# A change to a kernel

A Trainium2 kernel in raw Bass. Each change is traced through the code before it is run; then its result is given, and at the end why.

## The inputs

From the reference program:

~~~python
D_MODEL = 1024
BATCH = 1
SEQ = 256
DEPTH = 2
N_META = 16
N_A_LAYERS = DEPTH // 2
N_B_LAYERS = DEPTH - N_A_LAYERS
POOL_WINDOWS = (2, 4, 8, 16)
POOL_GROUP = D_MODEL // len(POOL_WINDOWS)
SB_HEADS = 16
SB_HEAD_DIM = D_MODEL // SB_HEADS
Q_BLOCK = 128
PEER_HEADS = 8
PEER_N_KEYS = 128
PEER_N_EXPERTS = PEER_N_KEYS * PEER_N_KEYS
PEER_TOPK = 16
PEER_QUERY_DIM = 256
PEER_HALF = PEER_QUERY_DIM // 2
PEER_CHUNK = 16
EPS = 1e-6
DEPTH_2 = 1
MEM_LEN = 256
MOBA_HEADS = 8
MOBA_HEAD_DIM = 64
MOBA_BLOCK = 256
MOBA_TOPK = 3
MOBA_Q_CHUNK = 32
RET_HEADS = 4
RET_QK_DIM = 128
RET_V_DIM = 128
RET_CHUNK = 128
ROPE_BASE = 10000.0
MEM_HEADS = 4
MEM_HEAD_DIM = 128
REL_BUCKETS = 32
REL_MAX_DIST = 2048
D_FF = 2816
CONV_WIDTH = 3
NEG_INF = -1e30
MOBA_W = MOBA_HEADS * MOBA_HEAD_DIM
RET_QK_W = RET_HEADS * RET_QK_DIM
RET_V_W = RET_HEADS * RET_V_DIM
MEM_W = MEM_HEADS * MEM_HEAD_DIM
IN_SPLIT_AT = tuple(int(s) for s in np.cumsum(IN_SIZES)[:-1])
D_IN = int(sum(IN_SIZES))
def setup_inputs(seed=0):
    out = dict(first_inputs(seed))
    for name, value in second_inputs(seed + 1).items():
        if name != "x":
            out[name + "_2"] = value
    return out
def setup_inputs(seed=0):
    import zlib
    import numpy as np
    out = dict(_drawn_inputs(seed))
    spreads = {}
    factors = {'kv_norm': 2.816,
     'k_norm': 5.648,
     'q_norm': 5.212,
     'g_mix_2': 4.879,
     'ret_gn_gain_2': 8.0,
     'g_mem_2': 8.0,
     'g_ffn_2': 14.77,
     'conv_b_2': 15.024,
     'g_final_2': 8.096,
     'rel_bias_2': 3.389}
    for name, (base, spread) in spreads.items():
        noise = np.random.default_rng([zlib.crc32(name.encode()), seed]).standard_normal(out[name].shape)
        drawn = base * np.exp(spread * noise) if base else spread * noise
        out[name] = jnp.asarray(drawn.astype(out[name].dtype))
    for name, factor in factors.items():
        out[name] = (out[name] * factor).astype(out[name].dtype)
    return out
~~~

## The kernel

This version passes the check below. Parts that the changes do not touch are left out, as marked.

~~~python
from contextlib import ExitStack
import numpy as np
import concourse.bass as bass
from concourse import mybir
D = 1024
SEQ = 256
META = 16
LTOK = SEQ + META
DC = D // 128
EPS = 1e-6
NEG = -1e30
EXPERTS = 128 * 128
# ... lines 13 to 17 left out
R = 6
NU = 6
# ... lines 20 to 22 left out
TILES = [(0, 128), (128, 128), (256, META)]
UNITS = [("pool", 2), ("wq", 16), ("keys", 2),
# ... lines 25 to 28 left out
N_UNITS = sum(n for _, n in UNITS)
N_RING = N_UNITS - 6
# ... lines 31 to 33 left out
ORDER = ["pool", "wq"] + FRONT + ["mem_k", "mem_v", "vr", "gr", "va", "qr", "kr", "qa", "ka", "qm",
# ... lines 35 to 38 left out
PLAN_PE = [dict(kv=5, v=7, k=19, q=31, qe=36, kt=38, qt=41, stick=43, o=68, oe=72, f1=76, wq=77, wqe=82, qr=83, sc=85,
                wq2=85, wqe2=90, qr2=91, sc2=93),
           dict(kv=5, v=7, k=12, q=17, qe=22, kt=24, qt=27, stick=29, o=67, oe=71, f1=75, wq=76, wqe=81, qr=82, sc=84,
                wq2=84, wqe2=89, qr2=90, sc2=92)]
PLAN_DVE = [dict(kv=4, xT=6, kd=33, kn=35, qd=38, qn=40, stick=44, o=69, f1=74, topk=87, topk2=107, end=126),
            dict(kv=4, xT=6, kd=18, kn=20, qd=24, qn=26, stick=30, o=68, f1=73, topk=86, topk2=106, end=126)]
PLAN_ACT = [dict(kv=4, v=20, k=32, ks=34, kt=40, q=38, qs=39, qt=42, stick=44, o=69, f1=74, wq=80, wqe=83, sc=86, wq2=88,
                 wqe2=91, sc2=94, topk=87, topk2=107, end=126),
            dict(kv=4, v=13, k=18, ks=19, kt=26, q=24, qs=25, qt=28, stick=30, o=68, f1=73, wq=79, wqe=82, sc=85, wq2=87,
                 wqe2=90, sc2=93, topk=86, topk2=106, end=126)]
# ... lines 49 to 57 stand in the diff
    return (5 * 2 * H * 4 + 6 + 5 * H * 3) / pick_steps(H)
LAG = 2
Y_AT = 3
YR_AT = (4, 5)
# ... lines 62 to 83 left out
def program(nc, xin, metain, units, cols, cst, cs2, poolm, bc_rows, peer_u, peer_v, mem, rel, out):
# ... lines 85 to 93 left out
    with ctx:
# ... lines 95 to 97 left out
        def S(name):
            if name not in sems:
                sems[name] = ctx.enter_context(nc.semaphore(name))
            return sems[name]
        h = sb("h", [128, 3, D])
        hn = sb("hn", [128, 3, D])
        xT = sb("xT", [128, DC, LTOK])
        colc = sb("colc", [128, NCOL])
        cstc = sb("cstc", [128, NCST])
        ss = sb("ss", [128, 32])
        rs = sb("rs", [128, 32])
        zb = sb("zb", [128, 512], bf16)
        bcF = sb("bcF", [128, D])
# ... lines 111 to 120 left out
        A2W = 13840
# ... lines 122 to 126 left out
        wring = sb("wring", [128, R, 1024])
        a1 = sb("a1", [128, A1W])
        ug = a1[:, 0:NU * 1024].rearrange("p (n d) -> p n d", d=1024)
        vg = a1[:, NU * 1024:A1W].rearrange("p (n d) -> p n d", d=1024)
        a2 = sb("a2", [128, A2W])
        late = sb("late", [128, 4096])
# ... lines 133 to 164 left out
        acc = sb("acc", [128, D])
# ... lines 166 to 214 left out
        mrg = [a2[:, 0:1024], spare]
        memx = pw
        up_cv = a2[:, pw_at:pw_at + 1024].rearrange("p (b k t) -> p b k t", b=2, k=2)
        aT = a2[:, pw_at + 1024:pw_at + 1536].rearrange("p (b t) -> p b t", b=2)
        kmT = h[:, 2, :].rearrange("p (j t) -> p j t", t=SEQ)
        vmem = hn[:, 2, :].rearrange("p (t d) -> p t d", t=2)
        keys1 = [h[:, 2, :], hn[:, 2, :]]
        xflat = xT[:, :, :].rearrange("p c t -> p (c t)")
        zs = [[xflat[:, 0:1024], xflat[:, 1024:2048]], [a1[:, 4096 - 1024:4096], a1[:, 11264:12288]],
              [hn[:, 0, :], hn[:, 1, :]]]
        bcL = bcF[:, :]
        ps = ctx.enter_context(nc.psum_tensor("ps", [128, 8, 512], fp32))
# ... lines 227 to 233 left out
        U0, in_dram = {}, []
        for name in ORDER:
            U0[name] = len(in_dram)
            whole, off, n = PARTS[name] if name in PARTS else (name, 0, start_of[name][1])
            in_dram += range(start_of[whole][0] + off, start_of[whole][0] + off + n)
        KEYS0, KEYS1 = start_of["keys"][0], start_of["keysA"][0]
        apart = [k + m for k in (KEYS0, KEYS1, start_of["keysB"][0]) for m in range(2)]
# ... lines 241 to 260 stand in the diff
            AT[tag] = tuple(n_)
            n_ = [a + b for a, b in zip(n_, k)]
        def high(n):
            i = n - SPLIT0
# ... lines 265 to 288 left out
        def _(sp):
            for t, (c0, P) in enumerate(TILES[:2]):
                sp.dma_start(h[:, t, :], xin[c0:c0 + P, :]).then_inc(S("ld_h"), 16)
            sp.dma_start(h[0:META, 2, :], metain).then_inc(S("ld_h"), 16)
            sp.dma_start(poolP.rearrange("p g s t -> p (g s t)"), poolm).then_inc(S("ld_p"), 16)
            sp.dma_start(cstc[:, :], cst).then_inc(S("ld_c"), 16)
            sp.dma_start(colc[:, :], cols).then_inc(S("ld_c"), 16)
            for n in range(N_RING):
                if n == 2:
                    sp.dma_start(bcP, bc_rows[2:3, :].to_broadcast([128, D])).then_inc(S("ld_s"), 16)
                    sp.dma_start(bcF[:, :], bc_rows[0:1, :].to_broadcast([128, D])).then_inc(S("ld_f"), 16)
                    for m in range(2):
                        sp.dma_start(keys0[:, m * 1024:(m + 1) * 1024], units[KEYS0 + m, :, :]).then_inc(S("ld_k"), 16)
                if n == U0["wqA"]:
                    sp.dma_start(early[:, 0:128], cs2[:, CS2["flip"]:CS2["flip"] + 128]).then_inc(S("ld_e"), 16)
                    sp.dma_start(early[:, 128:896], cs2[:, CS2["bucket"]:NCS2]).then_inc(S("ld_e"), 16)
                    sp.dma_start(tsb[0:32, 0:8], rel).then_inc(S("ld_e"), 16)
                if n == SPLIT0 + R + AHEAD:
                    sp.wait_ge(S("w_used"), SPLIT0 + AHEAD)
                    sp.dma_start(late[:, 0:128], cs2[:, 0:128]).then_inc(S("ld_m"), 16)
# ... lines 309 to 322 stand in the diff
                        sp.dma_start(weights(n)[:, 0, :], units[in_dram[n], :, :]).then_inc(S("kept"), 16)
                    continue
                i = ring_no[n]
                if i >= R:
                    sp.wait_ge(S("w_used"), ring_units[i - R] + 1)
                sp.dma_start(wring[:, i % R, :], units[in_dram[n], :, :]).then_inc(S(f"w{i % R}"), 16)
            for t in range(2):
                for a in range(2):
                    sp.wait_ge(S("fin"), 2 * t + a + 1)
                    sp.dma_start(out[t * 128:(t + 1) * 128, half(a)], hn[:, t, half(a)]).then_inc(S("stored"), 16)
            sp.wait_ge(S("stored"), 64)
# ... lines 334 to 346 left out
        def _(g):
            g.memset(zb[:, :], 0.0).then_inc(S("zeroed"), 1)
            g.memset(ss[:, :], 1.0).then_inc(S("zeroed"), 1)
# ... lines 350 to 355 left out
                                     bass.IndirectOffsetOnAxis(ap=eidx[:, t, k:k + 1], axis=0))\
                    .then_inc(S(f"u{n % NU}"), 16)
            def row_v(t, k, n):
                if n >= NV and on_dve(n - NV):
# ... lines 360 to 365 stand in the diff
            for l in range(2):
                for t, base in gathers(l):
                    count = 16 if t == 2 else SLOTS
                    for k in range(count + V_BEHIND):
# ... lines 370 to 376 left out
        def _(pe):
            owed = {}
            def claim(*banks):
                for b in banks:
                    if b in owed:
                        pe.wait_ge(*owed.pop(b))
            def owe(sem, val, *banks):
                for b in banks:
                    owed[b] = (S(sem), val)
            unit_n = [0]
            def unit():
                n = unit_n[0]
                unit_n[0] += 1
                pe.wait_ge(*loaded(n))
                return weights(n)[:, 0, :]
            def used(ins):
                ins.then_inc(S("w_used"), 1)
            def transposes(tag, src, tiles, chunks=DC, tb=6):
                for n, t in enumerate(tiles):
                    P = TILES[t][1]
                    pe.wait_ge(S("x_ready"), AT[tag][2] + n + 1)
# ... lines 398 to 401 left out
                    last.then_inc(S("turned"), 1)
                    owe("turned_out", AT[tag][3] + n + 1, tb, tb + 1)
            def tokens_out(lhs, tiles, chunks, reader, b0=0, first=0, between=None):
                for n, t in enumerate(tiles):
                    claim(b0 + 2 * n, b0 + 2 * n + 1)
                for c in range(chunks):
                    w = unit()
                    for n, t in enumerate(tiles):
# ... lines 410 to 416 left out
                for n, t in enumerate(tiles):
                    owe(reader, first + n + 1, b0 + 2 * n, b0 + 2 * n + 1)
            def cols_out(J, N, reader, banks, first=0, between=None, c0=0, x=xT):
                for j in range(J):
                    w = unit()
                    b = banks[j % len(banks)]
                    claim(b)
# ... lines 424 to 430 left out
            def x_at(c, c0, P):
                return xT[:, c, c0:c0 + P]
            pe.wait_ge(S("zeroed"), 1)
            for _ in range(WARM):
# ... lines 435 to 437 left out
            pe.wait_ge(S("x_ready"), AT["n0"][2] + 3)
            for c in range(DC):
                e = slice(c * 128, (c + 1) * 128)
# ... lines 441 to 457 stand in the diff
                                                    xT[:, 4 * u + 2 * g + c, c0:c0 + P],
                                                    mix_w[u][:, (2 * g + c) * 256:(2 * g + c + 1) * 256],
                                                    start=c == 0, stop=c == 1)
                    if t == 2:
# ... lines 462 to 468 stand in the diff
                    nc.tensor.matmul(ps[0:P, 6 + j, :], zb[:, 0:P], zb[:, :], start=True, stop=False)
            def keep_warm(n, b):
                claim(b)
                for _ in range(n):
                    nc.tensor.matmul(ps[:, b, :], zb[:, 0:128], zb[:, :], start=True, stop=True)
            def turn_half(tag, t, tb, a, ready, done):
                claim(tb + a)
                pe.wait_ge(S("x_ready"), ready)
                for c in range(4):
                    last = nc.tensor.transpose(ps[:, tb + a, c * 128:(c + 1) * 128],
                                               hn[:, t, (4 * a + c) * 128:(4 * a + c + 1) * 128], ident)
                last.then_inc(S("turned"), 1)
                owe("turned_out", AT[tag][3] + done, tb + a)
            def sums_slot(P, k, n, vfill):
# ... lines 483 to 489 left out
                for j in range(2):
                    last = nc.tensor.matmul(ps[0:P, 6 + j, :], diag[:, pe_slots[n] % 4, 0:P],
                                            vg[:, k % NV, j * 512:(j + 1) * 512], start=False,
                                            stop=n == 16 + 4 * SLOTS - 1)
                last.then_inc(S("vsum"), 1)
            def sums_end(t, m):
# ... lines 496 to 498 left out
                for j in range(2):
                    e = slice(j * 512, (j + 1) * 512)
                    last = nc.tensor.matmul(ps[0:P, 6 + j, :], ident[0:P, 0:P],
                                            acc[:, e] if m in (3, 4) else h[0:P, t, e], start=False, stop=True)
# ... lines 503 to 506 left out
            def q_unit(w, j, a, b):
                for c in range(DC):
                    last = nc.tensor.matmul(ps[:, j % 2, a:b], w[:, c * 128:(c + 1) * 128], xT[:, c, a:b],
                                            start=c == 0, stop=c == DC - 1)
                return last
            def head_scores(hd, tiles):
                for t in tiles:
                    c0, P = TILES[t]
                    b, o = ((2, 0), (2, 256), (3, 0))[t]
                    if t != 1:
                        claim(b)
                    for j in (2 * hd, 2 * hd + 1):
                        last = nc.tensor.matmul(ps[0:P, b, o:o + 128], qT0[:, j % 4, c0:c0 + P],
                                                keys0[:, j * 128:(j + 1) * 128], start=True, stop=True)
                        o += 128
                last.then_inc(S("sc0_pe"), 1)
                if 1 in tiles:
                    owe("scB", hd + 1, 2)
                    owe("scM", hd + 1, 3)
            def head_unit(j):
                w = unit()
                claim(j % 2)
                used(q_unit(w, j, 0, LTOK))
                owe("q0_ev", j // 2 + 2, j % 2)
            def f0_turned(tag, t):
# ... lines 532 to 549 stand in the diff
                used(q_unit(w2[j], j, 128, LTOK))
                owe("q0_ev", 2, j)
# ... lines 552 to 562 stand in the diff
            for hd, a in HEAD_AT.items():
                first.to(a)
                head_unit(2 * hd)
                first.to(a + 4)
                head_unit(2 * hd + 1)
                first.to(a + 7)
                pe.wait_ge(S("q0_ev"), hd + 2)
                head_scores(hd, [0, 1, 2])
            first.to(SLOTS + LAG)
            sums_end(0, 1)
            sums_begin(META)
            for k in range(16):
                sums_slot(META, k, m_base + k, 16 * ((m_base + k) // NV + 1))
            sums_end(2, 2)
            def front(i, bg):
# ... lines 578 to 584 left out
                def pair():
# ... lines 586 to 588 left out
                    return weights(n, 2)
                def tok_turned(src, P, sem, val, done, reader, first, b=2):
                    pe.wait_ge(S(sem), val)
                    claim(b, b + 1)
# ... lines 593 to 597 left out
                def query_turned(b):
                    claim(b)
# ... lines 600 to 604 left out
                def query_half(hf, stage, end, turn_at, score_at):
                    for m in range(4):
                        b = 2 * hf + m // 2
                        w = pair()
                        if m % 2 == 0:
                            claim(b)
                        for c in range(DC):
                            last = nc.tensor.matmul(ps[:, b, m % 2 * 256:m % 2 * 256 + 256], xT[:, c, c0:c0 + 128],
                                                    w[:, :, c * 128:(c + 1) * 128], start=c == 0, stop=c == DC - 1)
                        last.then_inc(S("w_used"), 2)
                        if m % 2:
                            owe("q1_raw", 4 * i + b + 1, b)
                        if m == 2:
                            query_turned(2 * hf)
                        at(stage, m + 1, 4, end)
                    at(turn_at)
# ... lines 621 to 627 stand in the diff
                                                keys1[j // 8][:, (j % 8) * 128:(j % 8 + 1) * 128], start=True, stop=True)
                    last.then_inc(S("sc1_pe"), 1)
                    owe("sc1_ev", 2 * i + hf + 1, 2 * hf, 2 * hf + 1)
                hT = lambda t: hn[0:TILES[t][1], t, :]
                at("kv")
                transposes("kv" + X, hT, kvt, tb=2)
                at("v")
                pe.wait_ge(S("turned_out"), AT["kv" + X][3] + len(kvt))
                x_kv = lambda c, c0, P: xT[:, c, (128 if P == META else c0):(128 if P == META else c0) + P]
# ... lines 637 to 641 left out
                for n, t in enumerate(kvt):
# ... lines 643 to 652 left out
                claim(8, 9)
# ... lines 654 to 656 left out
                transposes("f1" + X, hT, [i], tb=2)
                at("wq")
                pe.wait_ge(S("turned_out"), AT["f1" + X][3] + 1)
# ... lines 660 to 663 left out
            def stick(i, tick):
# ... lines 665 to 677 left out
                def after(p):
                    n = 8 * i + p
                    sp_ = st[:, p % 2, 1, 0:nk * 256].rearrange("p (r k n) -> p r k n", r=2, k=nk)
                    pe.wait_ge(S("sp"), n + 1)
# ... lines 682 to 774 left out
            pe.wait_ge(S("turned_out"), AT["nm"][3] + 2)
# ... lines 776 to 808 left out
            def ahead(i, t):
# ... lines 810 to 812 left out
                else:
                    pe.wait_ge(*loaded(n))
# ... lines 815 to 928 left out
            for n in range(12):
# ... lines 930 to 936 left out
                if n in YR_AT:
                    t = YR_AT.index(n)
                    b = 2 + (n + 1) % 2
                    pe.wait_ge(S("x_ready"), AT["yr"][2] + t + 1)
# ... lines 941 to 948 left out
            for t in range(2):
                pe.wait_ge(S("x_ready"), AT["mg"][2] + t + 1)
# ... lines 951 to 969 left out
        def _(act):
            def squares(tag, src, dst, tiles, col):
                for n, t in enumerate(tiles):
                    P = TILES[t][1]
                    nc.scalar.activation(dst(t), src(t), ACT.Square, accum_out=ss[0:P, col + n:col + n + 1])\
                        .then_inc(S("squared"), 1)
            def root(tag, ap):
                act.wait_ge(S("var_ready"), AT[tag][1] + 1)
                nc.scalar.activation(ap, ap, ACT.Sqrt).then_inc(S("std_ready"), 1)
            def hT(t):
                return hn[0:TILES[t][1], t, :]
            def hh(t):
                return h[0:TILES[t][1], t, :]
            def t_out(tag, tiles, dst, scale=1.0, tb=6):
                for n, t in enumerate(tiles):
                    c0, P = TILES[t]
                    act.wait_ge(S("turned"), AT[tag][3] + n + 1)
                    nc.scalar.activation(dst(c0, P), ps2(tb).rearrange("p (c n) -> p c n", n=128)[:, :, 0:P],
                                         ACT.Copy, scale=scale).then_inc(S("turned_out"), 1)
            def tokens_ev(units_done, tiles, dst, sem, func=ACT.Copy, b0=0):
                act.wait_ge(S("w_used"), units_done)
                for n, t in enumerate(tiles):
                    nc.scalar.activation(dst(t), ps2(b0 + 2 * n, TILES[t][1]), func).then_inc(S(sem), 1)
# ... lines 993 to 999 stand in the diff
                act.wait_ge(S("pool_pe"), c + 1)
                nc.scalar.activation(xT[:, c, :], ps[:, c, 0:LTOK], ACT.Copy, scale=gcol("mix0", c))\
                    .then_inc(S("pool_ev"), 1)
# ... lines 1003 to 1006 left out
            def coef(t, k, n):
                c, p = slice(k % 8, k % 8 + 1), pe_slots[n]
                act.wait_ge(S("gelu"), n + 1)
                nc.scalar.activation(cga[:, c], gel[:, c], ACT.Copy, scale=gates[t][:, k:k + 1]).then_inc(S("cga"), 1)
# ... lines 1011 to 1014 left out
                nc.scalar.activation(diag[:, p % 4, 0:W], unit_mat, ACT.Copy, scale=cga[:, c]).then_inc(S("diag_a"), 1)
# ... lines 1016 to 1024 left out
            def x_row(t):
                nc.scalar.activation(ps2(4), hT(t), ACT.Copy).then_inc(S("x_row"), 1)
            def y_out(t, m):
                act.wait_ge(S("y_pe"), m)
                nc.scalar.activation(hh(t), ps2(6, TILES[t][1]), ACT.Copy).then_inc(S("y"), 1)
            def gate_exps(l, t, h0=0):
                q = tk_number(l, t, h0)
                act.wait_ge(S("gx"), q)
                G = gates[t][:, 16 * h0:16 * (h0 + PICKS[q - 1][3])]
                nc.scalar.activation(G, G, ACT.Exp).then_inc(S("ge"), 1)
            def f0_root(tag, t):
                act.wait_ge(S("mix0_h"), t + 1)
                squares(tag, hh, hT, [t], 3 + t)
                root(tag, rs[:, 3 + t:4 + t])
            def f0_out(tag, t):
                t_out(tag, [t], lambda c0, P: xT[:, :, c0:c0 + P])
            def q_out(a, b, hd):
                nc.scalar.activation(qT0[:, 2 * hd % 4:2 * hd % 4 + 2, a:b], ps[:, 0:2, a:b], ACT.Copy)\
                    .then_inc(S("q0_ev"), 1)
            def scores_out(hd, tiles):
                e = slice(256 * hd, 256 * hd + 256)
                for t in tiles:
                    if t == 2:
                        nc.scalar.activation(s_meta[0:META, e], ps[0:META, 3, 0:256], ACT.Copy).then_inc(S("scM"), 1)
                        act.wait_ge(S("scM"), hd + 1)
                        act.dma_start(s_m[hd * META:(hd + 1) * META, :], s_meta[0:META, e]).then_inc(S("md"), 16)
                    else:
# ... lines 1052 to 1068 stand in the diff
            act.wait_ge(S("sc0_pe"), 2)
            scores_out(0, [1, 2])
            def head_q(hd):
                act.wait_ge(S("w_used"), U0["wq"] + 2 * hd + 2)
                q_out(0, LTOK, hd)
# ... lines 1074 to 1085 stand in the diff
            first = beside(a_base, 0, 0)
            todo = [(a + 6, head_q, (hd,)) for hd, a in HEAD_AT.items()]
            todo += [(a + 8, head_s, (hd,)) for hd, a in HEAD_AT.items()]
            for (t, h0), (a, b) in PICK_AT.items():
                H = PICKS[tk_number(0, t, h0) - 1][3]
                todo.append((int(a + (b - a) * gate_share(H)), gate_exps, (0, t, h0)))
# ... lines 1092 to 1100 left out
            def front(i, bg):
# ... lines 1102 to 1122 left out
                act.wait_ge(S("w_used"), U0["k" + X] + 8)
# ... lines 1124 to 1131 left out
                act.wait_ge(S("w_used"), U0["q" + X] + 8)
# ... lines 1133 to 1138 left out
                for n, t in enumerate(kvt):
                    P, k0 = TILES[t][1], (256 if t == 2 else 128 * t)
                    act.wait_ge(S("kt_pe"), 2 * i + n + 1)
                    nc.scalar.activation(kT[:, :, k0:k0 + P], ps2((2, 0)[n]).rearrange("p (c n) -> p c n", n=128)[:, :, 0:P],
                                         ACT.Copy, scale=gcol("knorm")).then_inc(S("k_norm"), 1)
# ... lines 1144 to 1154 left out
                def query_raw(b):
                    act.wait_ge(S("w_used"), U0["wq" + X] + 4 * b + 4)
                    nc.scalar.activation(s_sb1[:, 512 * b:512 * b + 512], ps[:, b, :], ACT.Copy).then_inc(S("q1_raw"), 1)
# ... lines 1158 to 1179 left out
            def stick(i, tick):
# ... lines 1181 to 1188 left out
                def weights(p):
                    n = 8 * i + p
                    w_ = st[:, p % 2, 0, 0:nk * 256]
                    act.wait_ge(S("dd"), n + 1)
                    nc.scalar.activation(w_, w_, ACT.Exp).then_inc(S("w"), 1)
                def out_(p):
                    n = 8 * i + p
                    act.wait_ge(S("o_pe"), n + 1)
                    nc.scalar.activation(oT[:, p, :], ps[:, p % 2, 384:512], ACT.Copy).then_inc(S("o_ev"), 1)
# ... lines 1198 to 1214 left out
            def w_high(n):
                if SPLIT0 <= n < N_RING:
                    act.wait_ge(*loaded(n))
                    if n >= SPLIT0 + AHEAD:
                        act.wait_ge(S("w_used"), n + 1 - (WH if n >= SPLIT0 + AHEAD + WH else AHEAD))
                    nc.scalar.activation(high(n), weights(n)[:, 0, :], ACT.Copy).then_inc(S("w_high"), 1)
            def x_high(tag, t, c0=0, c1=DC, done=1):
                act.wait_ge(S("turned_out"), AT[tag][3] + done)
                nc.scalar.activation(xH[:, c0:c1, t * 128:(t + 1) * 128],
                                     xT[:, c0:c1, t * 128:(t + 1) * 128], ACT.Copy).then_inc(S("x_high"), 1)
            def square_half(src, t, a, col):
                nc.scalar.activation(hn[:, t, half(a)], src, ACT.Square, scale=1.0 / 32,
                                     accum_out=ss[:, (COL2[col] if a else col):(COL2[col] if a else col) + 1])\
                    .then_inc(S("squared"), 1)
            def root_sum(tag, col):
                act.wait_ge(S("var_ready"), AT[tag][1] + 1)
# ... lines 1231 to 1238 left out
            for j in range(4):
                bg.to(SIDE["mem_k"] + 3 * (j + 1))
                act.wait_ge(S("w_used"), U0["mem_k"] + j + 1)
                nc.scalar.activation(kmT[:, j, :], ps[:, j % 2, 0:256], ACT.Copy).then_inc(S("km_ev"), 1)
            bg.to(SIDE["trev"])
            act.wait_ge(S("w_used"), U0["mem_v"] + 4)
            for t in range(2):
                nc.scalar.activation(vmem[:, t, :], ps[:, 2 + t, :], ACT.Copy).then_inc(S("vm_ev"), 1)
# ... lines 1247 to 1259 left out
            nc.scalar.activation(biasT.rearrange("p h y -> p (h y)"), ps[:, 0:4, :].rearrange("p b n -> p (b n)"),
                                 ACT.Copy).then_inc(S("bias"), 1)
# ... lines 1262 to 1273 left out
            def in_v(k, name, b0, sem, func=ACT.Copy):
                act.wait_ge(S("w_used"), U0[name] + 4)
# ... lines 1276 to 1285 left out
            n0 = U0["qr"]
            for j in range(20):
                w_high(n0 + j + 2)
                act.wait_ge(S("w_used"), n0 + j + 1)
                nc.scalar.activation(qkT[:, IN_T[j], :], ps[:, j % 4, 0:256], ACT.Copy).then_inc(S("iT_ev"), 1)
            act.preload_act_table_set("natural_log_exp_and_others")
            def soft_e(n):
# ... lines 1293 to 1300 left out
                for t, (a, b) in enumerate(spans):
                    col = 8 * (n % 2) + t
                    nc.scalar.activation(p_[:, a:b], src[:, a:b], ACT.Exp, bias=nmx[:, col:col + 1], scale=scale,
                                         accum_out=nmx[:, col + 2:col + 3]).then_inc(S("pe_"), 1)
            def soft_tev(n):
# ... lines 1306 to 1310 left out
                nc.scalar.activation(pw[:, n % 2, 512:512 + w_], ps[:, b, 0:w_], ACT.Copy).then_inc(S("pt_ev"), 1)
            def soft_oev(n):
# ... lines 1313 to 1319 left out
                nc.scalar.activation(dst, ps[r, 4 + n % 2, 0:256], ACT.Copy).then_inc(S("y_high"), 1)
            n0 = U0["in_z"]
            soft_e(0)
            for n in range(12):
                w_high(n0 + 2 * n + 2)
                if n == 0:
                    act.wait_ge(S("var_ready"), AT["ry"][1] + 1)
# ... lines 1327 to 1341 left out
                if n % 2:
                    m = n // 2
                    act.wait_ge(S("w_used"), n0 + 4 * m + 4)
# ... lines 1345 to 1348 left out
            n0 = U0["br"]
# ... lines 1350 to 1371 left out
            def a_high(j):
                act.wait_ge(S("a_T"), j + 1)
                nc.scalar.activation(aH[:, j, :], aT[:, j % 2, :], ACT.Copy).then_inc(S("a_high"), 1)
            n0 = U0["up"]
            for j in range(FFC):
                for k in range(2):
                    m = k * FFC + j
                    w_high(n0 + 2 * j + k + 2)
                    act.wait_ge(S("w_used"), n0 + 2 * j + k + 1)
# ... lines 1381 to 1398 left out
        def _(dve):
# ... lines 1400 to 1405 left out
            def hT(t):
                return hn[0:TILES[t][1], t, :]
            def hh(t):
                return h[0:TILES[t][1], t, :]
            def rstd(tag, src, dst, n_wait, width):
                if n_wait:
                    dve.wait_ge(S("squared"), AT[tag][0] + n_wait)
                v.tensor_scalar(dst, src, 1.0 / width, EPS, ALU.mult, ALU.add).then_inc(S("var_ready"), 1)
                dve.wait_ge(S("std_ready"), AT[tag][1] + 1)
                link(v.reciprocal(dst, dst))
            def norm(tag, tiles, col, src=hh, gain=None, dst=hT):
                rstd(tag, ss[:, col:col + len(tiles)], rs[:, col:col + len(tiles)], len(tiles), D)
                for n, t in enumerate(tiles):
# ... lines 1419 to 1422 left out
                    else:
                        i = v.scalar_tensor_tensor(hT(t), src(t), r, gain[0:P, :], ALU.mult, ALU.mult)
                    i.then_inc(S("x_ready"), 1)
            def t_out(tag, tiles, gain, free=None, tb=6, dst=xT):
                if free is not None:
                    dve.wait_ge(S("w_used"), free)
                for n, t in enumerate(tiles):
                    c0, P = TILES[t]
                    dve.wait_ge(S("turned"), AT[tag][3] + n + 1)
                    v.tensor_tensor(dst[:, :, c0:c0 + P], ps2(tb).rearrange("p (c n) -> p c n", n=128)[:, :, 0:P],
                                    gains(gain, P), ALU.mult).then_inc(S("turned_out"), 1)
            def add_h(units_done, sem, tiles):
                dve.wait_ge(S("w_used"), units_done)
                for n, t in enumerate(tiles):
# ... lines 1437 to 1442 stand in the diff
                v.tensor_scalar(firsts[:, a0:a0 + A], cc("iota", 16)[:, a0:a0 + A], float(B), float(at - a0 * B),
# ... lines 1444 to 1451 stand in the diff
            for t in range(3):
                if t < 2:
                    dve.wait_ge(S("mix_pe"), t + 1)
# ... lines 1455 to 1460 stand in the diff
                H = PICKS[q - 1][3]
                e = slice(16 * h0, 16 * (h0 + H))
                e2 = slice(32 * h0, 32 * (h0 + H))
# ... lines 1464 to 1556 left out
            def dot(t, k, n):
# ... lines 1558 to 1562 left out
                v.scalar_tensor_tensor(ug[:, n % NU, :], ug[:, n % NU, :], 1.0, hnm if t == 2 else ps2(4),
                                       ALU.mult, ALU.mult, accum_out=dots[:, k % 8:k % 8 + 1]).then_inc(S("dot"), 1)
            def coef(t, k, n, gate):
# ... lines 1566 to 1569 left out
                if on_dve(n):
# ... lines 1571 to 1578 left out
                    else:
                        old = acc[:, :]
                        dve.wait_ge(S("vdve"), d)
                    v.scalar_tensor_tensor(acc[:, :], vg[:, n % NV, :], cgt[:, c], old, ALU.mult, ALU.add)\
# ... lines 1583 to 1593 left out
                    if k >= 2:
                        coef(t, k - 2, base + k - 2, gates[t][:, k - 2:k - 1])
                return slot
            def flush(t, base, n):
# ... lines 1598 to 1606 stand in the diff
                if t == 2:
                    dve.wait_ge(S("md"), 16 * PEER_H)
                else:
                    dve.wait_ge(S("sc" + "AB"[t]), h0 + PICKS[tk_number(0, t, h0) - 1][3])
                topk(0, t, h0, lambda share: bg.to(a + (b - a) * share))
# ... lines 1612 to 1615 left out
            def front(i, bg):
# ... lines 1617 to 1625 left out
                def heads_scaled(tok, cols, sem):
                    P = tok.shape[0]
                    tok3 = tok.rearrange("p (g e) -> p g e", e=64)
                    v.tensor_tensor(tok3, tok3, hsum[0:P, cols].unsqueeze(2).to_broadcast([P, 16, 64]), ALU.mult)\
                        .then_inc(S(sem), 1)
                if i == 0:
                    dve.wait_ge(S("dot"), 16 + SLOTS)
                    v.memset(kT[:, :, LTOK:384], 0.0)
# ... lines 1634 to 1636 left out
                at("xT")
                dve.wait_ge(S("w_used"), U0["wq"] + 16 if i == 0 else U0["wqA"] + 16)
                for n, t in enumerate(kvt):
                    P = TILES[t][1]
                    c0 = 128 if t == 2 else TILES[t][0]
                    dve.wait_ge(S("turned"), AT["kv" + X][3] + n + 1)
                    src = ps2(2).rearrange("p (c n) -> p c n", n=128)[:, :, 0:P]
                    last = v.tensor_tensor(xT[:, :, c0:c0 + P], src, gains("kvn", P), ALU.mult)
                    if t == i:
                        last = v.tensor_tensor(xTq, src, gains("mix1", P), ALU.mult)
                    last.then_inc(S("turned_out"), 1)
                k_rows = [TILES[t][1] for t in kvt]
                at("kd")
                for n, P in enumerate(k_rows):
# ... lines 1651 to 1654 left out
                for n, P in enumerate(k_rows):
# ... lines 1656 to 1659 left out
                dve.wait_ge(S("q_rstd"), i + 1)
                heads_scaled(kq_tok[2], slice(32, 48), "q_tok")
                at("stick")
                stick(i, lambda p, more=0: bg.to(min(plan["o"], int(plan["stick"] + (plan["o"] - plan["stick"]) * p / 8) + more)))
# ... lines 1664 to 1670 stand in the diff
                    dve.wait_ge(S("sc1_ev"), 2 * i + hf + 1)
                    topk(1, i, 4 * hf, lambda share: at(a, share, 1, b))
                bg.to(SLOTS)
            def stick(i, tick):
                nk = 2 + i
                W = nk * 128
                valid = cc("valid", 384)[:, 384 - W:384].unsqueeze(1).to_broadcast([128, 2, W])
# ... lines 1678 to 1688 left out
                for p in range(8):
# ... lines 1690 to 1692 left out
                    v.scalar_tensor_tensor(t_, z_, 0.0, t_, ALU.max, ALU.add).then_inc(S("sp"), 1)
# ... lines 1694 to 1707 left out
            def w_low(n):
                if SPLIT0 <= n < N_RING:
                    dve.wait_ge(S("w_high"), n - SPLIT0 + 1)
                    v.tensor_tensor(low(n), weights(n)[:, 0, :], high(n), ALU.subtract).then_inc(S("w_low"), 1)
            def x_low(t):
                e = slice(t * 128, (t + 1) * 128)
                dve.wait_ge(S("x_high"), 1)
                v.tensor_tensor(xL[:, :, e], xT[:, :, e], xH[:, :, e], ALU.subtract).then_inc(S("x_low"), 1)
# ... lines 1716 to 1722 left out
            dve.wait_ge(S("turned"), AT["nm"][3] + 2)
# ... lines 1724 to 1736 left out
            def mean_square(tag, col):
                dve.wait_ge(S("squared"), AT[tag][0] + 2)
                v.tensor_tensor(rs[:, col:col + 1], ss[:, col:col + 1], ss[:, COL2[col]:COL2[col] + 1], ALU.add)\
                    .then_inc(S("var_ready"), 1)
            def inverse(tag, col):
                dve.wait_ge(S("std_ready"), AT[tag][1] + 1)
# ... lines 1743 to 1747 left out
            def t_out_half(tag, t, gain, tb, a, done):
                dve.wait_ge(S("turned"), AT[tag][3] + done)
                v.tensor_tensor(xT[:, 4 * a:4 * a + 4, t * 128:(t + 1) * 128],
                                ps[:, tb + a, :].rearrange("p (c n) -> p c n", n=128),
                                gains(gain, 128)[:, 4 * a:4 * a + 4, :], ALU.mult).then_inc(S("turned_out"), 1)
# ... lines 1753 to 1759 left out
            dve.wait_ge(S("squared"), AT["n2B"][0] + 1)
# ... lines 1761 to 1795 left out
            n0 = U0["qr"]
# ... lines 1797 to 1852 left out
            n0 = U0["in_z"]
# ... lines 1854 to 1857 left out
            for n in range(12):
# ... lines 1859 to 1871 left out
                if n == 0:
                    dve.wait_ge(S("std_ready"), AT["ry"][1] + 1)
# ... lines 1874 to 1881 left out
            n0 = U0["br"]
            for k in range(3):
                for c in range(4):
                    w_low(n0 + 4 * k + c + 2)
                for t in range(2):
                    if t == 0:
                        dve.wait_ge(S("t0_pe"), k + 1)
                    else:
                        dve.wait_ge(S("w_used"), n0 + 4 * k + 4)
# ... lines 1891 to 1911 left out
            def add_t(n, sem, t, units_done, b0):
                if t == 0:
                    dve.wait_ge(S("t0_pe"), n)
                else:
                    dve.wait_ge(S("w_used"), units_done)
# ... lines 1917 to 1939 left out
            n0 = U0["up"]
            for j in range(FFC):
                for k in range(2):
                    w_low(n0 + 2 * j + k + 2)
# ... lines 1944 to 1953 left out
                v.tensor_tensor(aT[:, j % 2, :], up_cv[:, j % 2, 0, :], up_cv[:, j % 2, 1, :], ALU.mult)\
                    .then_inc(S("a_T"), 1)
                if j:
                    a_low(j - 1)
# ... lines 1958 to 1964 stand in the diff
                                           ALU.mult, ALU.mult).then_inc(S("fin"), 1)
            add_t(5, "down_h", 0, N_RING, 4)
            mean_square("n4A", 19)
            add_t(5, "down_h", 1, N_RING, 4)
# ... lines 1969 to 1980 left out
def _pack_units(a):
# ... lines 1982 to 1986 left out
    kv, wq = a["w_kv"], a["peer_wq"]
    front = [_n(kv[:, :D]), _n(kv[:, D:]), _n(a["w_q"][0]), _n(a["w_o"][0]), _t(wq[1]), keys[1]]
    parts = [
        a["pool_w"][0].reshape(2, 2, 2, 128, 256).transpose(0, 3, 1, 2, 4).reshape(2, 128, 1024),
        _t(wq[0]), keys[0], *front, *front,
# ... lines 1992 to 2024 left out
    for hd in range(4):
# ... lines 2026 to 2072 left out
~~~

## The check

Each version is built for the chip and then run in the instruction-level simulator with its race detector on. The run must end, and the outputs must be finite and agree with the reference within bounds. A version can fail by a data race, a semaphore race, a deadlock, NaN or inf, wrong values, a read of memory that it has not written, or a refusal by the build. The simulator fills memory that was never written with NaN and refuses most reads of bytes that still belong to an earlier tile. The race detector takes semaphore waits and drains, with what follows from them, as order. Queue order serves between TensorE's matmuls and transposes, except in the row-tile case below; on another engine it does not order a compute instruction's write after an earlier compute instruction's read, whatever the distance. It also counts as data races, when nothing orders them, two engines on one PSUM bank and 32-partition quadrant, reads included; two matmuls from different row tiles of one tiling mode into one bank and quadrant; and two Pool instructions in which different Q7 cores both read or both write the same 16 partitions, the cores being counted from each operand's start partition. A wait on an engine's compute instruction covers its earlier compute instructions. Most reads of SBUF or PSUM bytes last written under another tensor's name are refused, padding included.

## Change 1, to the kernel above

~~~diff
--- before.py
+++ after.py
@@ -49,9 +49,9 @@
 ACT_FROM = 86
 PICKS = [(0, 0, 0, 1), (0, 0, 1, 1), (0, 0, 2, 2), (0, 0, 4, 2), (0, 0, 6, 2), (0, 2, 0, 1), (0, 1, 0, 4), (0, 1, 4, 4),
          (1, 0, 0, 4), (1, 0, 4, 4), (1, 1, 0, 4), (1, 1, 4, 4)]
-PICK_AT = {(0, 2): (10, 22), (0, 4): (28, 40), (0, 6): (46, 58), (2, 0): (58, 66), (1, 0): (66, 92), (1, 4): (92, 118)}
-HEAD_AT = {3: 0, 4: 9, 5: 18, 6: 27, 7: 36}
-WARM = 28
+PICK_AT = {(0, 1): (1, 9), (0, 2): (15, 26), (0, 4): (31, 43), (0, 6): (47, 58), (2, 0): (58, 66), (1, 0): (66, 92), (1, 4): (92, 118)}
+HEAD_AT = {2: 0, 3: 7, 4: 16, 5: 24, 6: 32, 7: 40}
+WARM = 34
 def pick_steps(H):
     return 5 * 2 * H * 4 + 6 + 5 * H * 3 + 8 + 6 * 4 * H
 def gate_share(H):
@@ -241,20 +241,28 @@
         assert sorted(in_dram + apart) == list(range(N_UNITS))
         assert len(in_dram) == N_RING
         KEPT = {U0["wq" + x] + 12 + m: m for x in "AB" for m in range(4)}
-        ring_units = [n for n in range(N_RING) if n not in KEPT]
+        early_at = {U0["pool"] + m: vg[:, m, :] for m in range(2)}
+        early_at.update({U0["wq"] + m: vg[:, 2 + m, :] for m in range(4)})
+        for m, place in enumerate([late[:, 2048:3072], late[:, 3072:4096], acc[:, :], a2[:, A2W - 1024:A2W]]):
+            early_at[U0["wq"] + 10 + m] = place
+        ring_units = [n for n in range(N_RING) if n not in KEPT and n not in early_at]
         ring_no = {n: i for i, n in enumerate(ring_units)}
         assert ring_no[U0["wqA"]] % 2 == ring_no[U0["wqB"]] % 2 == R % 2 == 0
         def weights(n, m=1):
             if n in KEPT:
                 return kept[:, KEPT[n]:KEPT[n] + m, :]
+            if n in early_at:
+                return early_at[n].unsqueeze(1)
             return wring[:, ring_no[n] % R:ring_no[n] % R + m, :]
         def loaded(n):
             if n in KEPT:
                 return S("kept"), 16 * len(set(KEPT.values()))
+            if n in early_at:
+                return (S("ahead0"), 32) if n < U0["wq"] else (S("ahead1"), 64) if n < U0["wq"] + 4 else (S("ahead2"), 64)
             return S(f"w{ring_no[n] % R}"), 16 * (ring_no[n] // R + 1)
         SPLIT0 = U0["vr"]
         AT, n_ = {}, [0, 0, 0, 0]
-        for tag, *k in [("n0", 3, 1, 3, 0), ("f0A", 1, 1, 1, 1), ("f0B", 1, 1, 1, 1), ("f0M", 1, 1, 1, 1),
+        for tag, *k in [("n0", 3, 1, 3, 0), ("f0A", 1, 1, 1, 2), ("f0B", 1, 1, 1, 1), ("f0M", 1, 1, 1, 1),
                         ("kvA", 2, 1, 2, 2), ("f1A", 1, 1, 1, 1), ("kvB", 1, 1, 1, 1), ("f1B", 1, 1, 1, 1), ("nm", 2, 1, 2, 2), ("n2A", 1, 1, 1, 1), ("n2B", 2, 1, 2, 2), ("ry", 0, 1, 0, 0),
                         ("yr", 0, 0, 2, 0), ("mg", 0, 0, 2, 0),
                         ("n3A", 2, 1, 2, 2), ("n3B", 2, 1, 2, 2), ("n4A", 2, 1, 0, 0), ("n4B", 2, 1, 0, 0)]:
@@ -309,14 +317,17 @@
                     sp.dma_start(late[:, 128:2688], cs2[:, CS2["cosq"]:CS2["bucket"]]).then_inc(S("ld_m"), 16)
                     sp.dma_start(bcG, bc_rows[3:4, 0:512].to_broadcast([128, 512])).then_inc(S("ld_m"), 16)
                 if n == U0["in_z"]:
-                    sp.dma_start(bcL, bc_rows[4:5, :].to_broadcast([128, D])).then_inc(S("ld_g"), 16)
+                    sp.dma_start(bcL, bc_rows[4:5, :].to_broadcast([128, D])).then_inc(S("ld_s"), 16)
                 if n == U0["oA"]:
                     sp.wait_ge(S("turned"), AT["kvA"][3] + 2)
                     for m in range(2):
-                        sp.dma_start(keys1[m], units[KEYS1 + m, :, :]).then_inc(S("ld_k1"), 16)
+                        sp.dma_start(keys1[m], units[KEYS1 + m, :, :]).then_inc(S("ld_k"), 16)
                 if n == U0["mem_k"]:
                     sp.wait_ge(S("eidx"), tk_number(1, 1, 4))
                     sp.dma_start(memx[:, :, :], mem.rearrange("(t p) d -> p t d", p=128)).then_inc(S("ld_mem"), 16)
+                if n in early_at:
+                    sp.dma_start(early_at[n], units[in_dram[n], :, :]).then_inc(loaded(n)[0], 16)
+                    continue
                 if n in KEPT:
                     if n < U0["wqB"]:
                         sp.wait_ge(S("sc0_pe"), PEER_H + 1)
@@ -360,6 +371,8 @@
                     g.wait_ge(S("vdve"), dve_slots[n + 1 - NV])
                 elif n >= NV:
                     g.wait_ge(S("vsum"), pe_slots[n + 1 - NV])
+                elif n < 6:
+                    g.wait_ge(S("w_used"), U0["wq"] + max(0, n - 1))
                 g.indirect_dma_start(vg[:, n % NV, :], None, peer_v,
                                      bass.IndirectOffsetOnAxis(ap=eidx[:, t, k:k + 1], axis=0))\
                     .then_inc(S(f"v{n % NV}"), 16)
@@ -441,17 +454,18 @@
                 P_ = poolP[:, c // 2, :, :]
                 nc.tensor.matmul(ps[:, c, 0:LTOK], hn[:, 0, e], P_[:, 0, :], start=True, stop=False)
                 nc.tensor.matmul(ps[:, c, 128:256], hn[:, 1, e], P_[:, 1, 128:256], start=False, stop=False)
-                nc.tensor.matmul(ps[:, c, 256:LTOK], hn[0:META, 2, e], P_[0:META, 2, 256:LTOK], start=False, stop=False)
-                nc.tensor.matmul(ps[:, c, 0:16], hn[0:META, 2, e], P_[0:META, 2, 0:16], start=False, stop=True)\
-                    .then_inc(S("pool_pe"), 1)
+                meta_at = ((c // 2) * 3 + 2) * LTOK
+                meta_cols = a1[0:META, meta_at:meta_at + 512].rearrange("p (a b) -> p a b", b=256)[:, :, 0:META]
+                nc.tensor.matmul(ps[:, c, :].rearrange("p (a b) -> p a b", b=256)[:, :, 0:META], hn[0:META, 2, e],
+                                 meta_cols, start=False, stop=True).then_inc(S("pool_pe"), 1)
                 owe("pool_ev", c + 1, c)
             pe.wait_ge(S("pool_ev"), DC)
             pe.wait_ge(S("pw"), 2)
             mix_w = [unit(), unit()]
-            def mix(t):
+            def mix(t, halves=(0, 1)):
                 c0, P = TILES[t]
-                claim(2 * t, 2 * t + 1)
-                for u in range(2):
+                for u in halves:
+                    claim(2 * t + u)
                     for g in range(2):
                         for c in range(2):
                             last = nc.tensor.matmul(ps[0:P, 2 * t + u, g * 256:(g + 1) * 256],
@@ -462,7 +476,8 @@
                         used(last)
                 if t < 2:
                     last.then_inc(S("mix_pe"), 1)
-                owe("mix0_h", t + 1, 2 * t, 2 * t + 1)
+                if halves[-1] == 1:
+                    owe("mix0_h", t + 1, 2 * t, 2 * t + 1)
             def sums_begin(P):
                 claim(6, 7)
                 for j in range(2):
@@ -532,18 +547,20 @@
                 transposes(tag, lambda t: hn[0:TILES[t][1], t, :], [t])
             mix(0)
             mix(1)
-            f0_turned("f0A", 0)
-            mix(2)
-            pe.wait_ge(S("turned_out"), AT["f0A"][3] + 1)
+            mix(2, (0,))
+            for a in range(2):
+                turn_half("f0A", 0, 6, a, AT["f0A"][2] + 1, 2)
+            mix(2, (1,))
+            pe.wait_ge(S("turned_out"), AT["f0A"][3] + 2)
             w2 = [unit(), unit()]
             claim(0, 1)
             for j in range(2):
                 last = q_unit(w2[j], j, 0, 128)
             last.then_inc(S("q00_pe"), 1)
-            f0_turned("f0B", 1)
             pe.wait_ge(S("q0_ev"), 1)
             pe.wait_ge(S("ld_k"), 32)
             head_scores(0, [0])
+            f0_turned("f0B", 1)
             f0_turned("f0M", 2)
             pe.wait_ge(S("turned_out"), AT["f0M"][3] + 1)
             for j in range(2):
@@ -552,11 +569,10 @@
             pe.wait_ge(S("q0_ev"), 2)
             pe.wait_ge(S("scA"), 1)
             head_scores(0, [1, 2])
-            for hd in (1, 2):
-                head_unit(2 * hd)
-                head_unit(2 * hd + 1)
-                pe.wait_ge(S("q0_ev"), hd + 2)
-                head_scores(hd, [0, 1, 2])
+            head_unit(2)
+            head_unit(3)
+            pe.wait_ge(S("q0_ev"), 3)
+            head_scores(1, [0, 1, 2])
             (_, a_base), (_, m_base), (_, b_base) = gathers(0)
             sums_begin(128)
             first = beside(a_base)
@@ -621,7 +637,7 @@
                     query_turned(2 * hf + 1)
                     at(score_at)
                     pe.wait_ge(S("q1_ev"), 4 * i + 2 * hf + 2)
-                    pe.wait_ge(S("ld_k1"), 32)
+                    pe.wait_ge(S("ld_k"), 64)
                     claim(2 * hf, 2 * hf + 1)
                     for j in range(8 * hf, 8 * hf + 8):
                         last = nc.tensor.matmul(ps[:, j // 4, (j % 4) * 128:(j % 4 + 1) * 128], qT1[:, j, :],
@@ -993,7 +1009,8 @@
             act.preload_act_table_set("sqrt_and_others")
             act.wait_ge(S("ld_h"), 48)
             act.wait_ge(S("zeroed"), 4)
-            squares("n0", hh, hT, [0, 1, 2], 0)
+            squares("n0", hh, hT, [0], 0)
+            squares("n0", hh, hT, [2], 2)
             root("n0", rs[:, 0:3])
             act.wait_ge(S("ld_c"), 32)
             for c in range(DC):
@@ -1052,17 +1069,19 @@
                         nc.scalar.activation(s_sb0[t][:, e], ps[:, 2, 256 * t:256 * t + 256], ACT.Copy)\
                             .then_inc(S("sc" + "AB"[t]), 1)
             f0_root("f0A", 0)
-            f0_out("f0A", 0)
+            act.wait_ge(S("turned"), AT["f0A"][3] + 1)
+            nc.scalar.activation(xT[:, 0:4, 0:128], ps[:, 6, :].rearrange("p (c n) -> p c n", n=128), ACT.Copy)\
+                .then_inc(S("turned_out"), 1)
             f0_root("f0B", 1)
+            f0_root("f0M", 2)
             act.wait_ge(S("q00_pe"), 1)
             q_out(0, 128, 0)
-            f0_out("f0B", 1)
-            f0_root("f0M", 2)
             act.wait_ge(S("sc0_pe"), 1)
             scores_out(0, [0])
+            f0_out("f0B", 1)
             f0_out("f0M", 2)
             act.wait_ge(S("x_ready"), AT["f0M"][2] + 1)
-            act.dma_start(bcF[:, :], bc_rows[1:2, :].to_broadcast([128, D])).then_inc(S("ld_f1"), 16)
+            act.dma_start(bcF[:, :], bc_rows[1:2, :].to_broadcast([128, D])).then_inc(S("ld_f"), 16)
             x_row(0)
             act.wait_ge(S("w_used"), U0["wq"] + 2)
             q_out(128, LTOK, 0)
@@ -1074,12 +1093,9 @@
             def head_s(hd):
                 act.wait_ge(S("sc0_pe"), hd + 2)
                 scores_out(hd, [0, 1, 2])
+            gate_exps(0, 0, 0)
             head_q(1)
             head_s(1)
-            gate_exps(0, 0, 0)
-            head_q(2)
-            head_s(2)
-            gate_exps(0, 0, 1)
             for hd in range(PEER_H):
                 act.dma_start(hnm[hd * META:(hd + 1) * META, :], hn[0:META, 2, :]).then_inc(S("md2"), 16)
             (_, a_base), (_, m_base), (_, b_base) = gathers(0)
@@ -1437,6 +1453,8 @@
                     v.tensor_tensor(hh(t), hh(t), ps2(2 * n, TILES[t][1]), ALU.add).then_inc(S(sem), 1)
             dve.wait_ge(S("zeroed"), 4)
             dve.wait_ge(S("ld_h"), 48)
+            v.scalar_tensor_tensor(hT(1), hh(1), 1.0, hh(1), ALU.mult, ALU.mult, accum_out=ss[:, 1:2])\
+                .then_inc(S("squared"), 1)
             norm("n0", [0, 1, 2], 0)
             dve.wait_ge(S("ld_c"), 32)
             for a0, A, B, at in PAIRS:
@@ -1444,8 +1462,8 @@
                                 ALU.mult, ALU.add)
             dve.wait_ge(S("ld_s"), 16)
             for u in range(2):
-                dve.wait_ge(S(f"w{u}"), 16)
-                w4 = wring[:, u, :].rearrange("p (g c d) -> p g c d", g=2, c=2)
+                dve.wait_ge(*loaded(u))
+                w4 = weights(u)[:, 0, :].rearrange("p (g c d) -> p g c d", g=2, c=2)
                 v.tensor_tensor(w4, w4, bcP[:, 512 * u:512 * u + 512].rearrange("p (g d) -> p g d", g=2)
                                 .unsqueeze(2).to_broadcast([128, 2, 2, 256]), ALU.mult).then_inc(S("pw"), 1)
             dve.wait_ge(S("ld_f"), 16)
@@ -1455,6 +1473,10 @@
                 else:
                     dve.wait_ge(S("w_used"), U0["pool"] + 2)
                 v.tensor_tensor(hh(t), hh(t), ps2(2 * t, TILES[t][1]), ALU.add).then_inc(S("mix0_h"), 1)
+                if t == 1:
+                    dve.wait_ge(S("turned"), AT["f0A"][3] + 2)
+                    v.tensor_copy(xT[:, 4:8, 0:128], ps[:, 7, :].rearrange("p (c n) -> p c n", n=128))\
+                        .then_inc(S("turned_out"), 1)
                 norm("f0" + "ABM"[t], [t], 3 + t, gain=bcF[:, :])
             def topk(l, t, h0=0, tick=lambda share: None):
                 q = tk_number(l, t, h0)
@@ -1598,9 +1620,8 @@
                 for k in (n - 2, n - 1):
                     coef(t, k, base + k, gates[t][:, k:k + 1])
             (_, a_base), (_, m_base), (_, b_base) = gathers(0)
-            for hd in range(2):
-                dve.wait_ge(S("scA"), hd + 1)
-                topk(0, 0, hd)
+            dve.wait_ge(S("scA"), 1)
+            topk(0, 0, 0)
             bg = Beside(straight(0, a_base))
             for (t, h0), (a, b) in PICK_AT.items():
                 bg.to(a)
@@ -1664,7 +1685,7 @@
                 at("f1")
                 dve.wait_ge(S("w_used"), U0["o" + X] + 8)
                 v.tensor_tensor(hh(i), hh(i), ps2(0), ALU.add).then_inc(S("wo_h"), 1)
-                dve.wait_ge(S("ld_f1"), 16)
+                dve.wait_ge(S("ld_f"), 32)
                 norm("f1" + X, [i], 11 + i, gain=bcF[:, :])
                 for hf, (a, b) in enumerate([("topk", "topk2"), ("topk2", "end")]):
                     at(a)
@@ -1958,7 +1979,7 @@
             a_low(FFC - 1)
             for c in range(FFC):
                 w_low(U0["down"] + c + 2)
-            dve.wait_ge(S("ld_g"), 16)
+            dve.wait_ge(S("ld_s"), 32)
             def finish(t):
                 for a in range(2):
                     v.scalar_tensor_tensor(hn[:, t, half(a)], h[:, t, half(a)], rs[:, 19 + t:20 + t], bcL[:, half(a)],
~~~

### Trace

1. Hunks in order.
 - `PICK_AT` gains `(0, 1): (1, 9)`; `HEAD_AT` becomes heads 2 to 7; `WARM` is 34.
 - `early_at` puts units pool 0-1 and wq 0-3 in `vg` slots 0-5, and wq 10-13 in `late[2048:4096]`, `acc` and `a2[12816:13840]`, on `ahead0`, `ahead1`, `ahead2`. `f0A` counts two turns.
 - `ld_g` joins `ld_s`, `ld_k1` joins `ld_k`, `ld_f1` joins `ld_f`. SP issues the early loads.
 - `row_v` waits on `w_used` for n < 6.
 - The two meta pool matmuls become one; `mix` is split by halves; f0A is turned by halves through banks 6 and 7.
 - f0B's turn moves after the first scores. Head 2 and pick (0, 1) move into the slot loop.
 - DVE takes one n0 square and half of the f0A evacuation.

2. Meta matmul. `meta_at = ((c // 2) * 3 + 2) * LTOK`: c=0 gives 544, c=4 gives 2176, c=7 gives 2992. The view takes columns +0..15 and +256..271; the last is 3263, inside 4·3·272 = 3264. That matches section s=2 of `poolP` if it starts at column 0 of `a1`; its declaration is left out. The output is bank c, columns 0-15 and 256-271, the same 32 columns as before. The first matmul, with `start=True`, covered 0:272, so the bits are set and the write adds. Same value.

3. Are the three n0 squares complete before `norm`? ACT writes `ss` columns 0 and 2, DVE column 1, each adding one to `squared`. `norm("n0", ...)` waits for 3, which needs all three, DVE's own included; the Trainium skill says a same-engine read-after-write on Vector needs such a wait. The fourth increment, f0A's, follows `root`, which waits for the `var_ready` DVE raises after that wait. No stray increment can meet it.

4. Early loads and their counts. `U0["pool"]` = 0 and `U0["wq"]` = 2. `ahead0` collects 2·16 = 32, `ahead1` 4·16 = 64, `ahead2` 4·16 = 64: each wait asks for the full sum. The ring now starts with units 6-11 in slots 0-5; unit 16 is ring 6 and waits `w_used >= ring_units[0] + 1 = 7`. Ten units leave the ring, so the parity assertion still holds. `early_at[n].unsqueeze(1)` serves `weights(n)[:, 0, :]`.

5. Can a V gather overwrite a weight still in use? For n = 0, 1 the wait is `w_used >= 2` (both pool units). n = 2 waits 3 (wq0), n = 3 waits 4, n = 4 waits 5, n = 5 waits 6 (wq3). Each equals the count after that unit's last matmul. DVE's in-place scaling is ordered through `pw`, then PE. `zs` reaches column 12288 of `a1`, so `vg` holds at least six slots. The waits need only head units 2 and 3, issued before `sums_begin(128)`; no cycle.

6. `acc` and `late`. `acc` holds wq12, read by head 6. `sums_end` reads `acc` only for m in (3, 4), the later tiles; tile 1's last pick waits for `scB` at 8, after that read. The `cs2` DMAs into `late` come after `w_used >= SPLIT0 + AHEAD`. Other early users of `late[2048:4096]` and the end of `a2` are left out.

7. f0A by halves. PE turns into bank 6, then 7; both owe `turned_out` at base+2. ACT waits `turned` at base+1 and reads bank 6; DVE waits base+2 and reads bank 7. Different banks, so no collision. Both write xT columns 0:128, while `mix(2, (1,))` reads 256:272; mix(0) preceded the transposes and PE finishes in order. PE waits for 2, both halves. f0B's increment comes only after that.

8. Does the front stall? ACT runs the f0B and f0M roots before `q_out(0, 128, 0)`. `f0_root("f0M", 2)` needs `mix0_h` 3; DVE waits `w_used >= 2`, from `mix(2, (1,))`, which PE issues before waiting for any q. DVE's copy needs `turned` base+2, which needs only x_ready of f0A. The scores claim bank 2 after `mix0_h` 2; `x_row` writes banks 4-5 after `x_ready` of f0M. The chain ends.

9. Merged semaphores. `ld_s`: the second DMA is issued at `in_z`, after ring waits that follow `pw`. `ld_k`: SP waits `turned` of kvA, raised by PE after its wait for 32. `ld_f`: ACT issues the second after `x_ready` of f0M, after DVE's wait for 16. None of the early waits can be met by a later increment.

10. Slot loop, the riskiest place. Pick (0, 1) needs `scA` 2, raised before the loop. Pick (0, 2) at DVE 15 needs head 3: PE 14, ACT 7+8 = 15. Pick (0, 4) at 31 needs head 5: PE 31, ACT 32. Pick (0, 6) at 47 needs head 7: PE 47, ACT 48. The old offsets were ACT 8, 26, 44 against DVE 10, 28, 46. Is there a cycle? If `to(a)` runs the steps below a, DVE at 31 has issued dots 0-30, and ACT must get through its step 31 before `head_s(5)`. A cycle arises only if that step waits for dot 31. PE runs `LAG` = 2 slots behind and DVE's `coef` handles k-2; ACT's step body is left out. The printed lines neither force the cycle nor exclude it.

11. Gate placement. H=1: share 61/93, so 1+8·0.656 = 6. H=2: share 116/172, so 22, 39 and 54. These follow DVE's own ticks. Pool's U gathers stop at slot 16, 32, 64 or 96 until `eidx`, after the picks ending at 9, 26, 43 and 58; each is in time.

12. Weighing. Buffers, counts and banks close. The riskiest new access is the V gather into the weights' slots, closed by `g.wait_ge(S("w_used"), U0["wq"] + max(0, n - 1))`. The one open matter is the one-step inversion of ACT 32 against DVE 31 and 48 against 47, a possible deadlock that depends on an unprinted step body. The forecast is a pass, with deadlock as the main alternative.

Verdict before the run: it passes the check (chance of passing: 62 in 100).

### Result

The version deadlocked.

~~~text
DeadlockException: Deadlock detected!
simulate(): machine quiescent with 10 timeline(s) still parked — deadlock:
  Core 0: DVE waits for ACT, ACT waits for DVE.
  Core 0: DVE is stuck at I-15723 (Max, kernel.py:1500): scA (Sem152) is 5 and must be >= 6. ACT I-11731 (Activation, kernel.py:1069) would add 1, but comes 5 instructions after I-11723, where ACT is stuck; 2 more instructions would add to it.
  Core 0: ACT is stuck at I-11723 (Activation, kernel.py:1022): dot (Sem136) is 31 and must be >= 32. DVE I-15730 (TensorScalarPtr, kernel.py:1585) would add 1, but comes 5 instructions after I-15723, where DVE is stuck; 496 more instructions would add to it.
  Core 0: PL is stuck at I-879 (RegisterMove, just before kernel.py:366): dot (Sem136) is 31 and must be >= 32. DVE I-15730 (TensorScalarPtr, kernel.py:1585) would add 1, but comes 5 instructions after I-15723, where DVE is stuck; 496 more instructions would add to it.
  Core 0: PE is stuck at I-5288 (EventSemaphore, just before kernel.py:506): diag_a (Sem155) is 31 and must be >= 32. ACT I-11729 (Activation, kernel.py:1032) would add 1, but comes 4 instructions after I-11723, where ACT is stuck; 238 more instructions would add to it.
  Core 0: SP
~~~

## Trying a fix

Step 10 found this cycle. ACT's `head_s(5)` at 32 gives `scA` 6, but ACT stops at `dot` 32; DVE, 31 dots issued, waits at 31 in pick (0, 4). Pick (0, 6) repeats it, 47 against 48. Both picks must start no earlier than `head_s`.

~~~diff
--- before.py
+++ after.py
@@ -50,5 +50,5 @@
 PICKS = [(0, 0, 0, 1), (0, 0, 1, 1), (0, 0, 2, 2), (0, 0, 4, 2), (0, 0, 6, 2), (0, 2, 0, 1), (0, 1, 0, 4), (0, 1, 4, 4),
          (1, 0, 0, 4), (1, 0, 4, 4), (1, 1, 0, 4), (1, 1, 4, 4)]
-PICK_AT = {(0, 1): (1, 9), (0, 2): (15, 26), (0, 4): (31, 43), (0, 6): (47, 58), (2, 0): (58, 66), (1, 0): (66, 92), (1, 4): (92, 118)}
+PICK_AT = {(0, 1): (1, 9), (0, 2): (15, 26), (0, 4): (32, 43), (0, 6): (48, 58), (2, 0): (58, 66), (1, 0): (66, 92), (1, 4): (92, 118)}
 HEAD_AT = {2: 0, 3: 7, 4: 16, 5: 24, 6: 32, 7: 40}
 WARM = 34
~~~

DVE now issues dot 31 before pick (0, 4) and dot 47 before pick (0, 6), so ACT reaches both `head_s` calls. Pick (0, 2) already ran at 15 against 15. The ends 43 and 58 stay, so `eidx` keeps its deadlines; the gate steps become 39 and 54, as before. The remaining risk is a fault later than slot 31, likely in left-out users of `acc`, `late` or the end of `a2`. Chance of passing: 77 in 100.

The patched version passed the check.

The pass confirms that the cycle is gone and that no further fault follows in the simulator; the patched version was not run on a chip. The patch cures the fault: each of the two moved picks now starts at the slot of the `head_s` it waits for. It gives up one slot of each pick's window, and keeps `HEAD_AT` and the rest of the change. The second half, 48 for pick (0, 6), was not run alone: its inversion rests on the slot numbers, with ACT's slot 47 taken to need its dot as slot 31 does, since ACT's step body is left out.

## Why change 1 failed

Scores copied out at ACT slot s come after s dots, so the pick that waits for them must stand at DVE slot s or later. The rule comes from in-order ACT, which the run showed waiting for slot 31's dot ahead of the copy that pick (0, 4) needs; that the other slots do the same is inferred, as the step body is left out. Before the change the picks (0, 2), (0, 4) and (0, 6) each stood two slots behind the copy they wait for, and the later picks further behind. A chip would hang too (not run): the waits are unsatisfiable, a cause that the Trainium skill's Debugging Trainium Hangs page lists.

The trace in hindsight. Step 10 reached the place and had the numbers: "The old offsets were ACT 8, 26, 44 against DVE 10, 28, 46". It then left the cycle neither forced nor excluded, and step 12 turned that into a forecast of a pass. The assumption was that ACT's slot 31 might run without that slot's dot.

The printed code argued against it. ACT's `coef` waits `act.wait_ge(S("gelu"), n + 1)` and scales `gel[:, c]` for the same k, while DVE's `dot` writes `dots[:, k % 8:k % 8 + 1]`. The line that makes `gel` is left out; if it reads `dots`, such a slot consumes the dot that DVE has yet to issue. The loss of the margin of 2 that these three picks had was the second sign.

Step 11's "each is in time" is right for the planned slots, but in the failing run pick (0, 4) never got past its wait. The counts rechecked in steps 4, 5 and 7 stand.

To carry over. When a retimed interleaving moves a consumer's wait or its producer on two in-order engines that also feed each other per slot, compare their slot numbers for every pair. A producer placed at a later slot than its consumer closes a cycle if its engine needs the consumer's next slot first.
